# A change to a kernel

A Trainium2 kernel in Tile. Each change is traced through the code before it is run; then its result is given, and at the end why.

## The inputs

From the reference program:

~~~python
D_MODEL = 1024
BATCH = 1
SEQ = 2048
DEPTH = 2
N_A_LAYERS = DEPTH // 2
N_B_LAYERS = DEPTH - N_A_LAYERS
HEAD_DIM = 128
GDN_HEADS = D_MODEL // HEAD_DIM
GDN_DK = HEAD_DIM
GDN_DV = HEAD_DIM
GDN_WIDTH = GDN_HEADS * HEAD_DIM
CONV_K = 4
CHUNK = 64
FOX_HEADS = D_MODEL // HEAD_DIM
FOX_WIDTH = FOX_HEADS * HEAD_DIM
Q_BLOCK = 128
EPS = 1e-6
kernel_name = "yoco_gdn_fox_hybrid"
_drawn_inputs = setup_inputs
def setup_inputs(seed: int = 0) -> dict:
    key = jax.random.key(seed)
    ks = jax.random.split(key, 24)
    D, W, H = D_MODEL, GDN_WIDTH, GDN_HEADS
    nA, nB = N_A_LAYERS, N_B_LAYERS
    def nrm(k, shape, fan_in):
        return jax.random.normal(k, shape, jnp.float32) * (fan_in ** -0.5)
    def gain(k, shape):
        return 1.0 + 0.05 * jax.random.normal(k, shape, jnp.float32)
    dt = jnp.exp(jax.random.uniform(ks[5], (nA, H), jnp.float32, math.log(1e-3), math.log(1e-1)))
    return {
        "x": jax.random.normal(ks[0], (BATCH, SEQ, D), jnp.float32),
        "gdn_pre_norm": gain(ks[1], (nA, D)),
        "gdn_w_in": nrm(ks[2], (nA, D, 4 * W + 2 * H), D),
        "gdn_conv_w": nrm(ks[3], (nA, CONV_K, 3 * W), CONV_K),
        "gdn_a_log": jnp.log(jax.random.uniform(ks[4], (nA, H), jnp.float32, 1.0, 16.0)),
        "gdn_dt_bias": dt + jnp.log(-jnp.expm1(-dt)),
        "gdn_o_norm": gain(ks[6], (nA, GDN_DV)),
        "gdn_w_out": nrm(ks[7], (nA, W, D), W),
        "gdn_post_norm": gain(ks[8], (nA, D)),
        "kv_norm": gain(ks[9], (D,)),
        "kv_w": nrm(ks[10], (D, 2 * FOX_WIDTH + FOX_HEADS), D),
        "kv_forget_bias": 1.0 + 0.5 * jax.random.normal(ks[11], (FOX_HEADS,), jnp.float32),
        "kv_k_norm": gain(ks[12], (HEAD_DIM,)),
        "fox_pre_norm": gain(ks[13], (nB, D)),
        "fox_w_in": nrm(ks[14], (nB, D, 2 * FOX_WIDTH), D),
        "fox_q_norm": gain(ks[15], (nB, HEAD_DIM)),
        "fox_w_out": nrm(ks[16], (nB, FOX_WIDTH, D), FOX_WIDTH),
        "fox_post_norm": gain(ks[17], (nB, D)),
    }
def setup_inputs(seed=0):
    import zlib
    import numpy as np
    out = dict(_drawn_inputs(seed))
    spreads = {}
    factors = {'kv_k_norm': 3.379, 'fox_q_norm': 3.12}
    for name, (base, spread) in spreads.items():
        noise = np.random.default_rng([zlib.crc32(name.encode()), seed]).standard_normal(out[name].shape)
        drawn = base * np.exp(spread * noise) if base else spread * noise
        out[name] = __import__('jax').numpy.asarray(drawn.astype(out[name].dtype))
    for name, factor in factors.items():
        out[name] = (out[name] * factor).astype(out[name].dtype)
    return out
~~~

## The kernel

This version passes the check below. Parts that the changes do not touch are left out, as marked.

~~~python
import math
from contextlib import ExitStack
import concourse.bass as bass
import concourse.tile as tile
from concourse import mybir
from concourse.masks import make_identity
from concourse._compat import with_exitstack
F32 = mybir.dt.float32
F32R = mybir.dt.float32r
BF16 = mybir.dt.bfloat16
I32 = mybir.dt.int32
AF = mybir.ActivationFunctionType
# ... lines 13 to 15 left out
P = 128
L = 2048
D = 1024
H = 8
KT = D // P
EPS = 1e-6
# ... lines 22 to 26 left out
C_KVN = 105
C_FPN = 113
# ... lines 29 to 34 left out
def setup(k, ins):
# ... lines 36 to 61 left out
    k.cols = cp.tile([P, P], F32, name="cols")
    with k.tc.tile_pool(name="ps0", bufs=1, space=PSUM) as pp:
        pt = pp.tile([P, P], F32, name="pt0")
        nc.tensor.transpose(out=pt, in_=rows, identity=k.ident)
        nc.vector.tensor_copy(k.cols, pt)
    sp.close()
    k.hon = cp.tile([P, 1], F32, name="hon")
    nc.vector.tensor_scalar(out=k.hon, in0=k.cols[:, C_ON:C_ON + 1], scalar1=0.5, scalar2=None, op0=ALU.mult)
    k.qns = cp.tile([P, 1], F32, name="qns")
    nc.vector.tensor_scalar(out=k.qns, in0=k.cols[:, C_QN:C_QN + 1], scalar1=SCALE, scalar2=None, op0=ALU.mult)
def softplus(k, pool, t, shape, nm):
# ... lines 73 to 78 left out
    nc.scalar.activation(e, a, AF.Exp, scale=-1.0)
    u = tl("u")
    nc.vector.tensor_scalar(out=u, in0=e, scalar1=1.0, scalar2=None, op0=ALU.add)
# ... lines 82 to 87 left out
    nc.vector.tensor_tensor(out=d, in0=d, in1=z, op=ALU.add)
# ... lines 89 to 91 left out
    nc.vector.tensor_tensor(out=r, in0=r, in1=z, op=ALU.add)
    nc.vector.tensor_tensor(out=r, in0=r, in1=e, op=ALU.mult)
    sp = tl("o")
    nc.vector.scalar_tensor_tensor(out=sp, in0=t, scalar=0.0, in1=r, op0=ALU.max, op1=ALU.add)
    return sp
def rsqrt(k, out, x, n):
    k.nc.gpsimd.tensor_tensor(out=out, in0=x, in1=k.mhalf[:, :n], op=ALU.pow)
# ... lines 99 to 106 left out
def gdn(k, ins, oT_d, chain, proj_, after_proj, wg_d):
    nc, tc = k.nc, k.tc
    NQ, TB, CH = 4, 512, 4
    G = 2
    U = G * CH
    def pool(st, name, bufs, side, **kw):
        return st.enter_context(tc.tile_pool(name=name, bufs=bufs, side=side, **kw))
# ... lines 114 to 117 left out
    p1 = pool(proj_, "gp1", 1, "right")
    p2 = pool(proj_, "gp2", 2, "right")
# ... lines 120 to 123 left out
    wab = p1.tile([P, KT, P], F32R, name="wab")
    wab_f = p1.tile([P, KT, 16], F32, name="wab_f")
    wz = p1.tile([P, P], F32, name="wab_z")
    nc.gpsimd.memset(wz, 0.0)
    nc.gpsimd.tensor_copy(wab, wz.unsqueeze(1).to_broadcast([P, KT, P]))
    nc.sync.dma_start(wab_f, w_in[:, 4 * D:4 * D + 16].rearrange("(t p) c -> p t c", p=P))
    nc.scalar.copy(wab[:, :, 0:16], wab_f)
    nc.vector.tensor_tensor(out=wab[:, :, 16:32], in0=wab_f, in1=f(wab[:, :, 0:16]), op=ALU.subtract)
    dtb = p1.tile([P, H], F32, name="dtb")
    nc.sync.dma_start(dtb, ins["gdn_dt_bias"].to_broadcast([P, H]))
    alog = p1.tile([P, H], F32, name="alog")
    nc.sync.dma_start(alog, ins["gdn_a_log"].to_broadcast([P, H]))
    negA = p1.tile([P, H], F32, name="negA")
    nc.scalar.activation(negA, alog, AF.Exp)
    nc.vector.tensor_scalar(out=negA, in0=negA, scalar1=-1.0, scalar2=None, op0=ALU.mult)
    halo = p1.tile([P, 24, 3], F32, name="halo")
# ... lines 140 to 144 left out
    NB = 4 * U
    NG = P // NB
    NS = 32 // NG
    unit = c1.tile([P, NS, 32], F32, name="unit")
    nc.gpsimd.memset(unit, 0.0)
    for cg in range(NG):
        un = unit[cg * NB:(cg + 1) * NB]
        nc.gpsimd.affine_select(out=un, in_=un, pattern=[[-NG, NS], [1, 32]], compare_op=ALU.not_equal,
                                fill=1.0, base=-cg, channel_multiplier=0)
# ... lines 154 to 162 stand in the diff
        wn, base, col = (("kv_w", 0, C_KVN), ("fox_w_in", 0, C_FPN), ("kv_w", D, C_KVN), ("fox_w_in", D, C_FPN))[i]
# ... lines 164 to 171 stand in the diff
        nc.sync.dma_start(w_d[ct, 0], f(wh))
        nc.sync.dma_start(w_d[ct, 1], f(wl))
    def bc(ap, n):
        return ap.unsqueeze(1).to_broadcast([ap.shape[0], n, ap.shape[-1]])
    def prep(qt):
        t0 = qt * TB
        q_ = f"q{qt}"
        xts = []
        xss = p2.tile([P, 4], F32, tag="xss", name=f"xss_{q_}")
        for tt in range(4):
            xt = p2.tile([P, D], F32, tag="x", bufs=4, name=f"x_{q_}_{tt}")
            with tc.high_priority() if qt == 0 else ExitStack():
                nc.sync.dma_start(xt, x[t0 + tt * P:t0 + (tt + 1) * P, :])
            junk = p1.tile([P, D], BF16, tag="junk", name=f"jx_{q_}_{tt}")
            nc.scalar.activation(junk, xt, AF.Square, accum_out=xss[:, tt:tt + 1])
            xts.append(xt)
        if qt == 0:
            for ct, pool_, tag, shape in ((H, c1, "Ai", [P, 32, 32]), (0, c2, "attn", [P, U, P])):
                wr = pool_.tile(shape, F32, tag=tag, name=f"wr0_{ct}").rearrange("p a b -> p (a b)")
                first[ct] = wr = wr.rearrange("p (t c) -> p t c", c=P)
                nc.sync.dma_start(wr, w_in[:, ct * P:(ct + 1) * P].rearrange("(t p) c -> p t c", p=P))
        xrs = p2.tile([P, 4], F32, tag="xrs", name=f"xrs_{q_}")
        step = 1 if qt == 0 else 4
        for tt in range(0, 4, step):
            some = slice(tt, tt + step)
            nc.vector.tensor_scalar(out=xss[:, some], in0=xss[:, some], scalar1=1.0 / D, scalar2=EPS, op0=ALU.mult,
                                    op1=ALU.add)
            rsqrt(k, xrs[:, some], xss[:, some], step)
        for tt in range(4):
            nc.vector.tensor_scalar(out=xts[tt], in0=xts[tt], scalar1=xrs[:, tt:tt + 1], scalar2=None, op0=ALU.mult)
        xh = [p1.tile([P, TB], F32R, tag="xh", bufs=10, name=f"xh_{q_}_{kt}") for kt in range(KT)]
        xl = [p1.tile([P, TB], F32R, tag="xl", bufs=10, name=f"xl_{q_}_{kt}") for kt in range(KT)]
        def turn(kt):
            pt = pm.tile([P, TB], F32, tag="tr", name=f"ptx_{q_}_{kt}")
            for tt in range(4):
                nc.tensor.transpose(out=pt[:, tt * P:(tt + 1) * P], in_=xts[tt][:, kt * P:(kt + 1) * P],
                                    identity=k.ident)
            g = k.cols[:, C_PRE + kt:C_PRE + kt + 1]
            nc.scalar.activation(xh[kt], pt, AF.Copy, scale=g)
            nc.vector.scalar_tensor_tensor(out=xl[kt], in0=pt, scalar=g, in1=f(xh[kt]),
                                           op0=ALU.mult, op1=ALU.subtract)
        def decay():
# ... lines 214 to 217 left out
            abT = p1.tile([32, TB], F32, tag="abT", name=f"abT_{q_}")
# ... lines 219 to 222 left out
            ab2 = p1.tile([P, CH, 32], F32, tag="ab2", name=f"ab2_{q_}")
            nc.vector.tensor_copy(ab2, pab2)
            ta = p1.tile([P, CH, H], F32, tag="ta", name=f"ta_{q_}")
            nc.vector.tensor_tensor(out=ta, in0=ab2[:, :, 0:8], in1=ab2[:, :, 16:24], op=ALU.add)
            nc.vector.tensor_tensor(out=ta, in0=ta, in1=bc(dtb, CH), op=ALU.add)
            sp = softplus(k, p1, ta, [P, CH, H], q_)
# ... lines 229 to 231 left out
            nc.vector.tensor_tensor(out=beta, in0=ab2[:, :, 8:16], in1=ab2[:, :, 24:32], op=ALU.add)
            nc.scalar.activation(beta, beta, AF.Exp, scale=-1.0)
            nc.vector.tensor_scalar(out=beta, in0=beta, scalar1=1.0, scalar2=None, op0=ALU.add)
# ... lines 235 to 243 left out
            gc = p1.tile([P, 3, CH, H], F32, tag="gc", name=f"gc_{q_}")
# ... lines 245 to 252 left out
        if qt > 0:
            for kt in range(KT):
                turn(kt)
            return [xh, xl, *decay()]
        state = [xh, xl]
        turns.extend((lambda kt=kt: turn(kt)) for kt in range(KT))
        turns.append(lambda: state.extend(decay()))
        return state
    def project(qt, hg, state, tiles):
# ... lines 262 to 270 left out
        def wsplit(col, nm):
            ct = col // P
# ... lines 273 to 279 left out
            if ct in first:
                wr = first.pop(ct)
            else:
                wr = p2.tile([P, D], F32, tag="x", bufs=4, name=f"wr_{nm}").rearrange("p (t c) -> p t c", c=P)
                nc.sync.dma_start(wr, w_in[:, col:col + P].rearrange("(t p) c -> p t c", p=P))
            nc.scalar.copy(wh, wr)
            for i in range(0, KT, 2):
                nc.gpsimd.tensor_tensor(out=wl[:, i:i + 2], in0=wr[:, i:i + 2], in1=f(wh[:, i:i + 2]), op=ALU.subtract)
            kept.append((ct, wh, wl))
# ... lines 289 to 291 left out
        def proj(col, nm):
            wh, wl = wsplit(col, nm)
            pp = pm.tile([P, TB], F32, tag="mm", name=f"pp_{nm}")
            if turns:
                turns.pop(0)()
            for kt in range(KT):
                if len(turns) > 1:
                    turns.pop(0)()
                mm3(nc, pp, wh[:, kt, :], wl[:, kt, :], xh[kt], xl[kt], kt == 0, kt == KT - 1)
                if kt == 6 and len(pend) > 1:
                    pend.pop(0)()
                yield
            if turns:
                turns.pop(0)()
            return pp
        def decays(h, E):
            rg = p1.tile([P, 2, CH, P], F32R, tag="rg", name=f"rg_{q_}_{h}")
            for i, gg in enumerate(state[3:5]):
                nc.gpsimd.tensor_tensor(out=rg[:, i], in0=bc(k.tri, CH),
                                        in1=f(gg[:, :, h:h + 1]).to_broadcast([P, CH, P]), op=ALU.mult)
# ... lines 312 to 318 left out
        for hl in range(G):
# ... lines 320 to 324 left out
            kqs.append(kq)
            vRs.append(vR)
            kds.append(kd)
# ... lines 328 to 330 left out
            else:
                late.append(lambda: decays(0, E))
# ... lines 333 to 335 left out
            for kind in (1, 0, 2):
                ct = kind * H + h
                nm = f"{q_}_{ct}"
                pp = yield from proj(ct * P, nm)
                if len(late) > 0:
                    late.pop(0)()
                beta, eg = state[2], state[5]
                def tail(h=h, hl=hl, us=us, kq=kq, vR=vR, kd=kd, E=E, ssn=ssn, rn=rn, vs=vs, kind=kind, ct=ct, nm=nm, pp=pp):
# ... lines 344 to 347 left out
                    cw = [k.cols[:, C_CONV + j * 24 + ct:C_CONV + j * 24 + ct + 1] for j in range(4)]
                    acc = p2.tile([P, TB], F32, tag="acc", name=f"acc_{nm}")
                    nc.scalar.activation(acc, pp, AF.Copy, scale=cw[3])
                    for j in range(3):
                        nc.vector.scalar_tensor_tensor(out=acc, in0=cx[:, j:j + TB], scalar=cw[j], in1=acc,
                                                       op0=ALU.mult, op1=ALU.add)
                    th = p2.tile([P, TB], F32, tag="th", bufs=3, name=f"th_{nm}")
                    nc.scalar.activation(th, acc, AF.Tanh, scale=0.5)
                    if kind == 2:
                        src = th.rearrange("p (c t) -> p c t", t=P)
                    else:
                        src = kq[:, :, 1 - kind, :]
                    nc.vector.scalar_tensor_tensor(out=src, in0=th.rearrange("p (c t) -> p c t", t=P), scalar=1.0,
                                                   in1=acc.rearrange("p (c t) -> p c t", t=P),
                                                   op0=ALU.add, op1=ALU.mult)
                    def rest():
# ... lines 364 to 366 left out
                        if kind < 2:
                            for c in range(CH):
                                junk = p2.tile([P, P], BF16, tag="junk2", name=f"j_{nm}_{c}")
                                nc.scalar.activation(junk, pt[:, c, :], AF.Square, accum_out=ssn[:, kind, c:c + 1])
                        if kind == 1:
                            for c in range(CH):
                                nc.scalar.activation(kd[:, c, :], pt[:, c, :], AF.Copy,
                                                     scale=eg[:, 2, c, h:h + 1])
                        if kind == 0:
                            nc.vector.tensor_scalar(out=ssn, in0=ssn, scalar1=4.0 * EPS, scalar2=None, op0=ALU.add)
# ... lines 377 to 402 left out
        for hl in range(G):
# ... lines 404 to 407 left out
            th = p2.tile([P, TB], F32, tag="th", bufs=3, name=f"thz_{q_}_{h}")
# ... lines 409 to 412 left out
    def finish(qt, hg, state, tiles):
# ... lines 414 to 452 left out
        py = ps.tile([P, U, 32], F32, tag="sc", name=f"py_{gn}")
# ... lines 454 to 480 left out
        for c in range(CH):
# ... lines 482 to 491 left out
            for hl in range(G):
# ... lines 493 to 495 left out
                with tc.high_priority():
                    nc.vector.scalar_tensor_tensor(out=R, in0=pas[hl][:, 0, :], scalar=neg[:, c, h:h + 1],
                                                   in1=vRs[hl][:, c, :], op0=ALU.mult, op1=ALU.add)
                Rs.append(R)
                o1 = c2.tile([P, P], F32, tag="o1", bufs=3, name=f"o1_{un}")
                nc.scalar.activation(o1, pas[hl][:, 1, :], AF.Copy, scale=eg[:, 0, c, h:h + 1])
                os_.append(o1)
            yield W_B
            ws = []
            for hl in range(G):
# ... lines 506 to 508 left out
                with tc.high_priority():
                    nc.scalar.activation(w, pas[hl][:, 2, :], AF.Copy, scale=brk2[:, u:u + 1])
                ws.append(w)
            yield W_C
# ... lines 513 to 516 left out
            for hl in range(G):
# ... lines 518 to 520 left out
                with tc.high_priority():
                    nc.vector.scalar_tensor_tensor(out=S[:, h, :], in0=S[:, h, :], scalar=eg[:, 1, c, h:h + 1],
                                                   in1=pas[hl][:, 3, :], op0=ALU.mult, op1=ALU.add)
                nc.vector.tensor_tensor(out=vR[:, c, :], in0=pas[hl][:, 0, :], in1=os_[hl], op=ALU.add)
                junk = c2.tile([P, P], BF16, tag="junk3", name=f"jo_{gn}_{u}")
                nc.scalar.activation(junk, vR[:, c, :], AF.Square, accum_out=sso[:, u:u + 1])
        with tc.high_priority():
            s1 = c1.tile([P, U], F32, tag="s1", name=f"s1_{gn}")
            nc.vector.tensor_tensor(out=s1, in0=rq, in1=rq, op=ALU.mult)
            nc.vector.scalar_tensor_tensor(out=s1, in0=s1, scalar=1.0 / P, in1=sso, op0=ALU.mult, op1=ALU.mult)
            nc.vector.tensor_scalar(out=s1, in0=s1, scalar1=EPS, scalar2=None, op0=ALU.add)
            s2 = c1.tile([P, U], F32, tag="s2", name=f"s2_{gn}")
            rsqrt(k, s2, s1, U)
            nc.vector.tensor_tensor(out=s2, in0=s2, in1=rq, op=ALU.mult)
        for hl in range(G):
            yield W_OUT if hl == 0 else W_OUT2
# ... lines 537 to 549 left out
    pend = []
    state = prep(0)
    sides = []
    for qt in range(NQ):
        for hg in range(H // G):
# ... lines 555 to 565 left out
            sides.append([0, finish(qt, hg, cur, tiles[0])])
# ... lines 567 to 569 left out
def weave(main, sides, to_end=False):
    n = 0
    while to_end or sides:
        if next(main, main) is main:
            break
        n += 1
        for s in list(sides):
            if s[0]:
                s[0] -= 1
            else:
                s[0] = next(s[1], -1)
# ... lines 581 to 583 left out
class Wout:
    def __init__(self, k, nm, oT_d, st, side, raw=None):
        self.k, self.nm, self.oT = k, nm, oT_d
        self.p2 = st.enter_context(k.tc.tile_pool(name=nm + "2", bufs=2, side=side))
        self.raw = raw or (lambda name: self.p2.tile([P, D], F32, tag="wr", bufs=3, name=name))
        self.two = []
    def open2(self, st, side):
        tc, nm = self.k.tc, self.nm
        self.p1 = st.enter_context(tc.tile_pool(name=nm + "1", bufs=1, side=side))
        self.py = st.enter_context(tc.tile_pool(name=nm + "y", bufs=2, side=side))
        self.pm = st.enter_context(tc.tile_pool(name=nm + "m", bufs=4, side=side, space=PSUM))
    def weights(self, w, post, ahead=()):
        k, nm, p1 = self.k, self.nm, self.p1
        nc = k.nc
        self.wh, self.wl = [t[0] for t in ahead], [t[1] for t in ahead]
        for kt in range(len(ahead), KT):
            wr = self.raw(f"{nm}wr{kt}")
            nc.sync.dma_start(wr, w[kt * P:(kt + 1) * P, :])
            wh = p1.tile([P, D], F32R, name=f"{nm}wh{kt}")
            wl = p1.tile([P, D], F32R, name=f"{nm}wl{kt}")
            split(k, wh, wl, wr)
            self.wh.append((wh[:, 0:512], wh[:, 512:D]))
            self.wl.append((wl[:, 0:512], wl[:, 512:D]))
            if kt < 2:
                self.two.append(self.load(kt))
        self.pb = p1.tile([P, D], F32, name=nm + "pb")
        nc.sync.dma_start(self.pb, post.to_broadcast([P, D]))
    def load(self, tt):
        k, p2, nc = self.k, self.p2, self.k.nc
        n = f"{self.nm}_{tt}"
        orr = self.raw("or" + n).rearrange("p (t c) -> p t c", c=P)
        nc.sync.dma_start(orr, self.oT[:, :, tt * P:(tt + 1) * P].rearrange("h p t -> p h t"))
        oh = p2.tile([P, KT, P], F32R, tag="oh", name="oh" + n)
        ol = p2.tile([P, KT, P], F32R, tag="ol", name="ol" + n)
        split(k, oh, ol, orr)
        return oh, ol
    def run(self, res, out, rstd=None):
        k, nm, py, wh, wl, pb = self.k, self.nm, self.py, self.wh, self.wl, self.pb
        nc = k.nc
        def sums(tt):
            return [self.pm.tile([P, 512], F32, tag="mm", name=f"pp{nm}_{tt}_{hf}") for hf in range(2)]
        def product(tile_, kt, hf):
            (oh, ol), pps = tile_
            mm3(nc, pps[hf], oh[:, kt], ol[:, kt], wh[kt][hf], wl[kt][hf], kt == 0, kt == KT - 1)
        def finish(tt, pps):
            n = f"{nm}_{tt}"
            rows = slice(tt * P, (tt + 1) * P)
            xr = py.tile([P, D], F32, tag="xr", name="xr" + n)
            nc.sync.dma_start(xr, res[rows, :])
            ss = py.tile([P, 2], F32, tag="ss", name="ss" + n)
            y = py.tile([P, D], F32, tag="y", name="y" + n)
            for hf in range(2):
                cs = slice(hf * 512, hf * 512 + 512)
                nc.scalar.activation(y[:, cs], pps[hf], AF.Square, accum_out=ss[:, hf:hf + 1])
            s1 = py.tile([P, 1], F32, tag="s1", name="s1" + n)
            nc.vector.tensor_tensor(out=s1, in0=ss[:, 0:1], in1=ss[:, 1:2], op=ALU.add)
            nc.vector.tensor_scalar(out=s1, in0=s1, scalar1=1.0 / D, scalar2=EPS, op0=ALU.mult, op1=ALU.add)
            rs = py.tile([P, 1], F32, tag="rs", name="rs" + n)
            rsqrt(k, rs, s1, 1)
            for hf in range(2):
                cs = slice(hf * 512, hf * 512 + 512)
                nc.vector.scalar_tensor_tensor(out=y[:, cs], in0=pps[hf], scalar=rs, in1=pb[:, cs],
                                               op0=ALU.mult, op1=ALU.mult)
                add = nc.gpsimd if tt < L // P - 1 or rstd is not None else nc.vector
                add.tensor_tensor(out=y[:, cs], in0=y[:, cs], in1=xr[:, cs], op=ALU.add)
                nc.sync.dma_start(out[rows, cs], y[:, cs])
            if rstd is not None:
                for hf in range(2):
                    nc.scalar.activation(xr[:, hf * 512:hf * 512 + 512], y[:, hf * 512:hf * 512 + 512], AF.Square,
                                         accum_out=ss[:, hf:hf + 1])
                nc.vector.tensor_tensor(out=s1, in0=ss[:, 0:1], in1=ss[:, 1:2], op=ALU.add)
                nc.vector.tensor_scalar(out=s1, in0=s1, scalar1=1.0 / D, scalar2=EPS, op0=ALU.mult, op1=ALU.add)
                rsqrt(k, rstd[:, tt:tt + 1], s1, 1)
        early = 5
        two = [(self.two[tt], sums(tt)) for tt in range(2)]
        for kt in range(early):
            for t in two:
                for hf in range(2):
                    product(t, kt, hf)
                    yield
        for tt in range(L // P):
            t = two[tt] if tt < 2 else (self.load(tt), sums(tt))
            for hf in range(2):
                for kt in range(early if tt < 2 else 0, KT):
                    product(t, kt, hf)
                    yield
            if tt > 0:
                finish(*last)
            last = (tt, t[1])
        finish(*last)
PRODUCTS = ("P1", "P6", "P7", "P5", "P2", "P4", "P3")
class Shared:
    KINDS = ("k", "q", "v", "z")
    BLOCKS = (((0, 0), (1, 1)), ((2, 2), (3, 0), (4, 1)), ((5, 2), (6, 0), (7, 1)))
    def __init__(self, k, ins, dram, wg_d, st):
        tc = k.tc
        self.k, self.ins, self.wg = k, ins, wg_d
        self.kT, self.qT, self.v, self.z, self.c = dram
        self.a1 = st.enter_context(tc.tile_pool(name="sA", bufs=1, side="left"))
        self.p1 = st.enter_context(tc.tile_pool(name="s1", bufs=1, side="left"))
        self.p2 = st.enter_context(tc.tile_pool(name="s2", bufs=2, side="left"))
        self.ph = st.enter_context(tc.tile_pool(name="sh", bufs=2, side="left", space=PSUM))
        self.rows = {}
        self.quads = {}
    def open2(self, st):
        tc = self.k.tc
        def pool(name, bufs, **kw):
            return st.enter_context(tc.tile_pool(name=name, bufs=bufs, side="right", **kw))
        self.rw = pool("tw", 3)
        self.tt = pool("tt", 1)
        self.rg = pool("tg", 3)
        self.a2 = pool("tA", 1)
        self.q1 = pool("t1", 1)
        self.q2 = pool("t2", 2)
        self.py = pool("ty", 3, space=PSUM)
        self.px = pool("tx", 3, space=PSUM)
    def prep(self, p, slot, h_d):
# ... lines 701 to 710 stand in the diff
                for j in range(4):
                    kt = kg * 4 + j
# ... lines 713 to 718 stand in the diff
            hi = pool.tile([P, 4, P], F32R, tag=f"h{name}_{slot}", name=f"h{name}_{p}")
            lo = pool.tile([P, 4, P], F32R, tag=f"l{name}_{slot}", name=f"l{name}_{p}")
            split(k, hi, lo, src)
            self.rows[name, slot] = hi, lo
        def both(out, a, b, op):
            nc.gpsimd.tensor_tensor(out=out, in0=a, in1=b, op=op)
        s1 = p2.tile([P, 4, P], F32, tag="s1", name=f"s1_{p}")
        both(s1, q[1, 0], q[1, 1], ALU.add)
        parts(q[0, 0], "P1")
        yield
        both(q[1, 0], q[0, 0], q[1, 0], ALU.subtract)
        both(q[0, 0], s1, q[0, 0], ALU.subtract)
        parts(q[0, 0], "P6")
        yield
        parts(q[1, 0], "P7")
        yield
        parts(s1, "P5")
        yield
        parts(q[0, 1], "P2")
        yield
        parts(q[1, 1], "P4")
        yield
        both(q[0, 1], q[0, 1], q[0, 0], ALU.subtract)
        parts(q[0, 1], "P3")
        yield
# ... lines 744 to 753 stand in the diff
            nc.vector.tensor_scalar(out=wr[:, kt], in0=wr[:, kt], scalar1=k.cols[:, C_KVN + kt:C_KVN + kt + 1],
                                    scalar2=None, op0=ALU.mult)
# ... lines 756 to 762 stand in the diff
        pf = self.ph.tile([P, 4, P], F32, tag="tr", name=f"pf{p}")
        for i, terms in enumerate(((("P1", 0), ("P2", 4)), (("P5", 0), ("P4", 8)))):
            for j, (name, w0) in enumerate(terms):
                for kt in range(4):
                    for n, part in enumerate(self.rows[name, slot]):
                        nc.tensor.matmul(pf[:, i], self.wf[:, w0 + kt], part[:, kt], start=i + j + kt + n == 0,
                                         stop=j + kt + n == 5, skip_group_check=True)
        fT = q1.tile([32, 2, P], F32, tag="fT", name=f"fT{p}")
        nc.vector.tensor_copy(fT, pf[0:32, 0:2])
        yield
        pf2 = self.ph.tile([P, 4, P], F32, tag="tr", name=f"pg{p}")
        for i in range(2):
            nc.tensor.transpose(out=pf2[:, i, 0:32], in_=fT[:, i], identity=k.ident[0:32, 0:32])
        f2 = q1.tile([P, 2, 2 * H], F32, tag="f2", name=f"f2{p}")
        nc.vector.tensor_copy(f2, pf2[:, 0:2, 0:2 * H])
        nc.vector.tensor_tensor(out=self.t[:, 2 * p:2 * p + 2], in0=f2[:, :, 0:H], in1=f2[:, :, H:2 * H], op=ALU.add)
    def raw(self, g):
        kind, j = g % 8 // 2, g % 2
        for hf in range(2):
            w = self.rw.tile([P, 4, 2, 256], F32, tag="w", name=f"w{g}_{hf}")
            self.k.nc.sync.dma_start(w.rearrange("p t a b -> p t (a b)"),
                                     self.wg[kind, hf * 4:hf * 4 + 4, :, j * 512:j * 512 + 512].rearrange("t p c -> p t c"))
            self.quads[g, hf] = w
    def sums(self, g, i):
# ... lines 787 to 790 left out
        t = T[g, f"T{i}"] = T[g, "T2"] if i == 4 else self.tt.tile([P, 4, 256], F32, tag=f"T{i}", name=f"T{g}_{i}")
# ... lines 792 to 801 left out
    def run(self, h_d):
        k, q2 = self.k, self.q2
        nc = k.nc
        NG = 8 * len(self.BLOCKS)
        work = [(g, name) for g in range(NG) for name in PRODUCTS]
        ready = []
        ahead = 2
        pend = []
        def tick():
            for e in list(pend):
                e[0] -= 1
                if e[0] < 0:
                    pend.remove(e)
                    e[1]()
        self.raw(0)
        for i in (1, 2, 3):
# ... lines 818 to 824 stand in the diff
            pairs = self.BLOCKS[b]
            pi = n % 7
            if pi == 0:
                cc, one, X, Y = {}, {}, {}, {}
                if g + 1 < NG:
                    self.raw(g + 1)
                self.sums(g, 4)
            if g + 1 < NG and pi in (2, 4, 5):
                self.sums(g + 1, {2: 1, 4: 2, 5: 3}[pi])
            if n + ahead < len(work):
                ready.append(self.columns(*work[n + ahead]))
            bh, bl = ready.pop(0)
            for p, slot in pairs:
                ah, al = self.rows[name, slot]
                nm = f"{g}_{p}"
                if name == "P1":
# ... lines 841 to 847 stand in the diff
                first = name in ("P1", "P7")
                last = name in ("P2", "P6", "P4", "P3")
                for kt in range(4):
                    for j, (a, w) in enumerate(((ah, bh), (ah, bl), (al, bh))):
                        nc.tensor.matmul(R, a[:, kt], w[:, kt], start=first and kt + j == 0,
                                         stop=last and kt + j == 5, skip_group_check=True)
                if name != "P1":
                    c = cc[p]
                    c11, c12, c21, c22 = (c[:, i, j * 256:j * 256 + 256] for i in range(2) for j in range(2))
# ... lines 857 to 859 left out
                    nc.scalar.copy(c11, R)
                else:
                    dst, src = {"P6": (c12, one[p]), "P7": (c21, c12), "P5": (c22, c21), "P4": (c21, c12), "P3": (c12, c12)}[name]
                    nc.vector.tensor_tensor(out=dst, in0=src, in1=R, op=ALU.add)
                if name == "P3":
                    self.finish(g, p, c, pend)
                tick()
            if b + 1 < len(self.BLOCKS):
                nxt = self.BLOCKS[b + 1]
# ... lines 869 to 892 stand in the diff
            if g == NG - 2 and pi == 6:
                self.gates()
        while pend:
            tick()
    def finish(self, g, p, c, pend):
        k, q2 = self.k, self.q2
        nc = k.nc
        kind, j = self.KINDS[g % 8 // 2], g % 2
        n = f"{g}_{p}"
# ... lines 902 to 915 stand in the diff
                pt = self.ph.tile([P, 4, P], F32, tag="tr", name=f"ptr{n}_{hh}")
                for i in range(4):
                    h, t = i // 2, i % 2
                    nc.tensor.transpose(out=pt[:, i], in_=c8[:, 4 * t + 2 * hh + h], identity=k.ident)
                kt_ = q2.tile([P, 2, 256], F32, tag="kt", name=f"kt{n}_{hh}")
                nc.scalar.activation(kt_.rearrange("p a b -> p (a b)"), pt.rearrange("p a b -> p (a b)"), AF.Copy,
# ... lines 922 to 934 stand in the diff
        k, t = self.k, self.t
        nc = k.nc
        NT = L // P
        class Slices:
            def __init__(s):
                s.n = 0
            def tile(s, shape, dt, tag=None, name=None):
                if s.n == 0:
                    s.big = self.rw.tile([P, 4, 2, 256], F32, tag="w", name="small").rearrange("p t a b -> p (t a b)")
                w = 1
                for e in shape[1:]:
                    w *= e
                ap = s.big[:, s.n * P:s.n * P + w]
                s.n += (w + P - 1) // P
                return ap if len(shape) == 2 else ap.rearrange("p (a b) -> p a b", b=shape[2])
        pool = Slices()
        fb = self.q1.tile([P, H], F32, name="fb")
        nc.sync.dma_start(fb, self.ins["kv_forget_bias"].rearrange("(a h) -> a h", a=1).to_broadcast([P, H]))
        nc.vector.tensor_tensor(out=t, in0=t, in1=fb.unsqueeze(1).to_broadcast([P, NT, H]), op=ALU.add)
# ... lines 954 to 959 left out
        cc = pool.tile([P, 2 * NT, H], F32).rearrange("p (k a) b -> p k a b", k=2)
        nc.vector.tensor_copy(cc.rearrange("p k a b -> p k (a b)"), pc[:, 0:2])
        car = pool.tile([P, NT, H], F32)
        nc.vector.memset(car[:, 0], 0.0)
        for tt in range(1, NT):
            nc.vector.tensor_tensor(out=car[:, tt], in0=car[:, tt - 1], in1=cc[:, 1, tt - 1], op=ALU.add)
        cn = pool.tile([P, H, NT], F32)
        nc.vector.tensor_tensor(out=cn.rearrange("p h t -> p t h"), in0=car, in1=cc[:, 0], op=ALU.add)
# ... lines 968 to 972 left out
class Attention:
# ... lines 974 to 976 left out
    def run(self, dram, oT_d, stl, str_, w_out, then):
# ... lines 978 to 980 left out
        NT = L // P
        p1 = stl.enter_context(tc.tile_pool(name="a1", bufs=1, side="left"))
        p2 = stl.enter_context(tc.tile_pool(name="a2", bufs=2, side="left"))
# ... lines 984 to 988 left out
        self.raw = lambda name: p2.tile([P, 2, D], F32, tag="cd", name=name)[:, 0]
        def ahead():
# ... lines 991 to 995 left out
            for kt in range(KT):
                if kt % 2 == 0:
                    wr = p2.tile([P, 2, D], F32, tag="cd", name=f"wra{kt}")
                    nc.sync.dma_start(wr, w_out[kt * P:(kt + 2) * P, :].rearrange("(t p) c -> p t c", p=P))
                if kt < 2:
                    hl = []
                    for j in (2 * kt, 2 * kt + 1):
                        t = p1.tile([P, 1024 + P * (j + 1)], F32R, tag=f"s2_{j}", name=f"wb{kt}_{j}")
                        hl.append((t[:, 0:512], t[:, 512:D]))
                elif kt == 2:
                    hl = [[half(p1, f"s1_{2 * i + j}", 512 + P * (2 * i + j + 1)) for j in range(2)] for i in range(2)]
# ... lines 1007 to 1012 left out
                else:
                    t = pa.tile([P, L], F32R, tag="cb", bufs=1, name="wb7")
                    hl = [(t[:, i:i + 512], t[:, i + 512:i + D]) for i in (0, D)]
                if kt > 0:
                    with behind():
                        for hf in range(2):
                            split(k, *todo[hf], nc.gpsimd if hf else None)
                todo = [(hl[0][hf], hl[1][hf], wr[:, kt % 2, hf * 512:hf * 512 + 512]) for hf in range(2)]
                self.ahead.append(hl)
                yield
            with behind():
                for hf in range(2):
                    split(k, *todo[hf], nc.gpsimd if hf else None)
            yield
# ... lines 1027 to 1037 left out
        def raw_split(t, h, b):
            hi = pa.tile([P, 512], F32R, tag=t + "h", bufs=A_KV[t], name=f"{t}h{h}_{b}")
            lo = pa.tile([P, 512], F32R, tag=t + "l", bufs=A_KV[t], name=f"{t}l{h}_{b}")
            with behind():
                split(k, hi, lo, raws.pop((t, h, b)), nc.vector if (t, b) == ("k", 1) or h == 0 and t == "k" else nc.gpsimd)
            (keys if t == "k" else vals)[h, b] = hi, lo
        def load_c(h):
            cbs[h] = pa.tile([P, L], F32, tag="cb", bufs=1, name=f"cb{h}")
            nc.sync.dma_start(cbs[h], c_d[h:h + 1, :].to_broadcast([P, L]))
        def group_load(h, g):
# ... lines 1048 to 1053 left out
            else:
                cd = cds[h, g] = p2.tile([P, L], F32, tag="cd", name="cd" + n)
# ... lines 1056 to 1058 left out
            else:
                nc.gpsimd.tensor_tensor(out=cd[:, 0:W], in0=cbs[h][:, 0:W],
                                        in1=cbs[h][:, g * 512:g * 512 + 1].to_broadcast([P, W]), op=ALU.subtract)
        def group_split(h, g):
            qh = pa.tile([P, 512], F32R, tag="qh", name=f"qh{h}_{g}")
            ql = pa.tile([P, 512], F32R, tag="ql", name=f"ql{h}_{g}")
            with behind():
                split(k, qh, ql, raws.pop(("q", h, g)), nc.vector if g == 1 or h == 0 else nc.gpsimd)
# ... lines 1067 to 1078 left out
        def scores():
# ... lines 1080 to 1085 left out
            for i, (h, g) in enumerate(order):
                nxt = order[i + 1] if i + 1 < len(order) else None
                n = f"{h}_{g}"
                qh, ql, cm = qs.pop((h, g))
# ... lines 1090 to 1093 left out
                for ii in range(4):
                    n2 = f"{n}_{ii}"
                    w = (ii + 1) * P
                    s = p1.tile([P, g * 512 + w], F32, tag=f"s{g}_{ii}", name="s" + n2)
# ... lines 1098 to 1117 left out
                    for j in range(g + 1):
# ... lines 1119 to 1124 left out
                        nc.vector.tensor_tensor_reduce(out=s[:, ks], in0=pp[:, 0:wj],
                                                       in1=cd[:, ks] if j < g else cm[:, 0:w], scale=1.0,
                                                       scalar=NEG if j == 0 else mx[:, j - 1:j], op0=ALU.add,
                                                       op1=ALU.max, accum_out=mx[:, j:j + 1])
                        if j < g:
                            yield
                    nm = p2.tile([P, 1], F32, tag="nm", name="nm" + n2)
# ... lines 1132 to 1134 left out
                    mark.append(e.ins)
                    Ps.append(s)
                    cm = cmn
                    yield
        def weights(h, g, j):
# ... lines 1140 to 1149 left out
            mark.append(split(k, ph[:, cs], pl[:, cs], pt[:, cs]))
# ... lines 1151 to 1154 left out
        def gate(h, g):
            n = f"{h}_{g}"
            zr = zs.pop((h, g))
# ... lines 1158 to 1170 left out
        for i in range(A_LEAD):
            next(sc)
# ... lines 1173 to 1182 left out
        for i, (h, g, j) in enumerate(steps):
            next(sc, None)
            if i + A_AHEAD < len(steps):
                ws.append(weights(*steps[i + A_AHEAD]))
# ... lines 1187 to 1197 left out
            if i > len(steps) - A_LEAD and (i - len(steps) + A_LEAD) % 2 == 1:
                next(out_w, None)
# ... lines 1200 to 1216 left out
def tile_yoco(ctx, tc, *args):
# ... lines 1218 to 1221 left out
    k.cp = ctx.enter_context(tc.tile_pool(name="const", bufs=1, side="left"))
    dp = ctx.enter_context(tc.tile_pool(name="dram", bufs=1, space=DRAM))
    setup(k, ins)
    oT = dp.tile([H, P, L], F32, name="oT_d")
    h_d = dp.tile([L, D], F32, name="h_d")
    wg_d = dp.tile([4, KT, P, D], F32, name="wg_d")
    dram = (dp.tile([H, P, L], F32, name="kT_d"), dp.tile([H, P, L], F32, name="qT_d"), dp.tile([L, D], F32, name="v_d"),
            dp.tile([L, D], F32, name="z_d"), dp.tile([H, L], F32, name="c_d"))
    o2 = dp.tile([H, P, L], F32, name="o2_d")
    chain, proj_, wo, sa, ar, sb, al, ar2, wf, wf2 = (ExitStack() for _ in range(10))
    w1 = []
    def open_w1():
        w1.append(Wout(k, "wg", oT, wo, "right"))
        w1[0].open2(wo, "right")
    sides = gdn(k, ins, oT, chain, proj_, open_w1, wg_d)
    w1[0].weights(ins["gdn_w_out"][0], ins["gdn_post_norm"])
    k.hrs = k.cp.tile([P, L // P], F32, name="hrs")
    steps = w1[0].run(ins["x"][0], h_d, k.hrs)
# ... lines 1240 to 1248 stand in the diff
            ready.pop(0)
            next(parts)
    for _ in parts:
        pass
    wo.close()
    sh.open2(sb)
    sh.run(h_d)
    sb.close()
# ... lines 1257 to 1259 left out
    def load_w2(at):
        if not w2:
            w2.append(Wout(k, "wf", o2, wf, "left", at.raw))
        w2[0].two.append(w2[0].load(len(w2[0].two)))
# ... lines 1264 to 1268 left out
    for _ in w2.run(h_d, out[0]):
# ... lines 1270 to 1272 left out
    wf.close()
# ... lines 1274 to 1277 left out
_OUTS = [((1, L, D), "float32")]
def kernel(**inputs):
# ... lines 1280 to 1286 left out
    for name in _INS:
        a = _np.ascontiguousarray(inputs[name])
        arrays[f"in_{name}_dram"] = a
        args.append(nc.dram_tensor(f"in_{name}_dram", a.shape, _mybir.dt.from_np(a.dtype), kind="ExternalInput").ap())
    for i, (shape, dtype) in enumerate(_OUTS):
        dt = _mybir.dt.from_np(_np.dtype(dtype))
        args.append(nc.dram_tensor(f"out_{i}_dram", shape, dt, kind="ExternalOutput").ap())
# ... lines 1294 to 1297 left out
~~~

## The check

Each version is built for the chip and then run in the instruction-level simulator with its race detector on. The run must end, and the outputs must be finite and agree with the reference within bounds. A version can fail by a data race, a semaphore race, a deadlock, NaN or inf, wrong values, a read of memory that it has not written, or a refusal by the build. The simulator fills memory that was never written with NaN and refuses most reads of bytes that still belong to an earlier tile. Tile gives a tile its slot at its first write; tiles of one tag take their slots in the order in which the code first writes them, while other ready work may be reordered; a deadlock over slots is found when the kernel is built.

## Change 1, to the kernel above

~~~diff
--- before.py
+++ after.py
@@ -154,9 +154,14 @@
     w_d = pool(chain, "gwd", 1, "left", space=DRAM).tile([32, 2, P, KT, P], F32, name="w_d")
     kept = []
     gained = [(i, kt) for i in range(4) for kt in range(KT)]
-    count = [0]
+    count = [1]
+    loaded = []
     def gain():
         count[0] += 1
+        if count[0] % 3 == 1 and loaded:
+            i, kt, wr, col = loaded.pop(0)
+            nc.scalar.activation(wr, wr, AF.Copy, scale=k.cols[:, col + kt:col + kt + 1])
+            nc.sync.dma_start(wg_d[i, kt], wr)
         if count[0] % 3 or not gained:
             return
         i, kt = gained.pop(0)
@@ -164,8 +169,7 @@
         w = ins[wn] if wn == "kv_w" else ins[wn][0]
         wr = p2.tile([P, D], F32, tag="x", bufs=4, name=f"wgr{i}_{kt}")
         nc.sync.dma_start(wr, w[kt * P:(kt + 1) * P, base:base + D])
-        nc.scalar.activation(wr, wr, AF.Copy, scale=k.cols[:, col + kt:col + kt + 1])
-        nc.sync.dma_start(wg_d[i, kt], wr)
+        loaded.append((i, kt, wr, col))
     turns, first = [], {}
     def keep():
         ct, wh, wl = kept.pop(0)
@@ -701,10 +705,14 @@
         k, p1, p2 = self.k, self.p1, self.p2
         nc = k.nc
         q = {}
+        def load(tt):
+            ht = p2.tile([P, D], F32, tag="ht", bufs=1, name=f"ht{tt}")
+            nc.sync.dma_start(ht, h_d[tt * P:(tt + 1) * P, :])
+            return ht
+        ht = load(2 * p)
+        yield
         for i in range(2):
             tt = 2 * p + i
-            ht = p2.tile([P, D], F32, tag="ht", bufs=1, name=f"ht{tt}")
-            nc.sync.dma_start(ht, h_d[tt * P:(tt + 1) * P, :])
             nc.vector.tensor_scalar(out=ht, in0=ht, scalar1=k.hrs[:, tt:tt + 1], scalar2=None, op0=ALU.mult)
             for kg in range(2):
                 pt = self.ph.tile([P, 4, P], F32, tag="tr", name=f"pth{tt}_{kg}")
@@ -713,6 +721,8 @@
                     nc.tensor.transpose(out=pt[:, j, :], in_=ht[:, kt * P:(kt + 1) * P], identity=k.ident)
                 q[i, kg] = p2.tile([P, 4, P], F32, tag=f"q{i}{kg}", name=f"q{p}_{i}{kg}")
                 nc.scalar.copy(q[i, kg], pt)
+                if (i, kg) == (0, 1):
+                    ht = load(2 * p + 1)
                 yield
         pool = self.a2 if slot == 2 else self.a1
         def parts(src, name):
@@ -744,10 +754,10 @@
     def forget_weights(self):
         k = self.k
         nc = k.nc
-        self.wf = self.q1.tile([P, 12, P], F32R, name="wf")
-        wz = self.q2.tile([P, 2, 512], F32, tag="cc", bufs=4, name="wfz")
-        nc.gpsimd.memset(wz[:, 0, 0:P], 0.0)
-        nc.gpsimd.tensor_copy(self.wf, wz[:, 0, 0:P].unsqueeze(1).to_broadcast([P, 12, P]))
+        self.wf = self.p1.tile([P, 12, P], F32R, name="wf")
+        wz = self.p2.tile([P, 4, P], F32, tag="s1", name="wfz")
+        nc.gpsimd.memset(wz[:, 0], 0.0)
+        nc.gpsimd.tensor_copy(self.wf, wz[:, 0].unsqueeze(1).to_broadcast([P, 12, P]))
         wr = wz[:, 1, 0:12 * H].rearrange("p (t h) -> p t h", h=H)
         nc.sync.dma_start(wr[:, 0:KT], self.ins["kv_w"][:, 2 * D:2 * D + H].rearrange("(t p) c -> p t c", p=P))
         for kt in range(KT):
@@ -756,7 +766,7 @@
         nc.vector.tensor_tensor(out=wr[:, KT:12], in0=wr[:, 4:KT], in1=wr[:, 0:4], op=ALU.subtract)
         nc.scalar.copy(self.wf[:, :, 0:H], wr)
         nc.vector.tensor_tensor(out=self.wf[:, :, H:2 * H], in0=wr, in1=f(self.wf[:, :, 0:H]), op=ALU.subtract)
-        self.t = self.q1.tile([P, L // P, H], F32, name="ft")
+        self.t = self.p1.tile([P, L // P, H], F32, name="ft")
     def forget(self, p, slot):
         k, q1 = self.k, self.q1
         nc = k.nc
@@ -818,7 +828,9 @@
             self.sums(0, i)
         for n in range(ahead):
             ready.append(self.columns(*work[n]))
-        self.forget_weights()
+        gates = [self.forget(*pair) for pair in self.BLOCKS[0]]
+        for x in gates + gates:
+            next(x, None)
         later = []
         for n, (g, name) in enumerate(work):
             b, gi = g // 8, g % 8
@@ -841,7 +853,7 @@
                     X[p] = self.px.tile([P, 2, 256], F32, tag="X", name=f"X{nm}")
                     one[p] = self.rg.tile([P, 256], F32, tag="one", name=f"one{nm}")
                 elif name == "P6":
-                    cc[p] = q2.tile([P, 2, 512], F32, tag="cc", bufs=4, name=f"cc{nm}")
+                    cc[p] = q2.tile([P, 2, 512], F32, tag="cc", bufs=5, name=f"cc{nm}")
                 elif name == "P7":
                     Y[p] = self.py.tile([P, 2, 256], F32, tag="Y", name=f"Y{nm}")
                 R = X[p][:, int(name == "P6")] if name in ("P1", "P6", "P2") else Y[p][:, int(name in ("P5", "P3"))]
@@ -869,24 +881,24 @@
                 if b == 0:
                     if gi == 1 and pi == 0:
                         later = [self.prep(*nxt[0], h_d)]
-                    if gi == 1:
-                        next(later[0], None)
-                    if gi == 2:
+                    if gi in (1, 2):
                         next(later[0], None)
                     soon = nxt[1:]
                 else:
                     soon = nxt
                 if gi == 5 and pi == 0:
                     later = [self.prep(p, s, h_d) for p, s in soon]
-                if gi in (5, 6) and pi < 4:
+                if gi in (5, 6) and pi < 5:
                     next(later[gi - 5])
                 if gi == 7:
                     for x in later[:2]:
                         next(x, None)
+                    if pi == 4 and len(later) > 2:
+                        next(later[2])
                     if pi == 6 and len(later) > 2:
                         for _ in range(4 + 7):
                             next(later[2])
-            if gi in (1, 3) and pi in (0, 2, 4) and pi // 2 < len(pairs) and gi == 1:
+            if b and gi == 1 and pi in (0, 2, 4):
                 fg = self.forget(*pairs[pi // 2])
                 next(fg)
                 pend.append([3, lambda fg=fg: next(fg, None)])
@@ -902,14 +914,22 @@
         flat = c.rearrange("p a b -> p (a b)")
         if kind in "kq":
             c8 = flat.rearrange("p (a d) -> p a d", d=P)
-            sq = self.q1.tile([P, 8, P], F32, tag="sq", name="sq" + n)
-            nc.scalar.activation(sq, c8, AF.Square)
-            ss = q2.tile([P, 8], F32, tag="kss", name="kss" + n)
-            nc.vector.tensor_reduce(out=ss, in_=sq, axis=mybir.AxisListType.X, op=ALU.add)
-            nc.vector.tensor_scalar(out=ss, in0=ss, scalar1=1.0 / P, scalar2=EPS, op0=ALU.mult, op1=ALU.add)
-            rs = q2.tile([P, 8], F32, tag="krs", name="krs" + n)
-            rsqrt(k, rs, ss, 8)
-            nc.vector.tensor_tensor(out=c8, in0=c8, in1=rs.unsqueeze(2).to_broadcast([P, 8, P]), op=ALU.mult)
+            ss = q2.tile([P, 8], F32, tag="kss", bufs=4, name="kss" + n)
+            rs = q2.tile([P, 8], F32, tag="krs", bufs=4, name="krs" + n)
+            def squares(hf):
+                sq = self.q1.tile([P, 4, P], F32, tag="sq", name=f"sq{n}_{hf}")
+                nc.scalar.activation(sq, c8[:, 4 * hf:4 * hf + 4], AF.Square)
+                nc.vector.tensor_reduce(out=ss[:, 4 * hf:4 * hf + 4], in_=sq, axis=mybir.AxisListType.X, op=ALU.add)
+            def root():
+                squares(1)
+                nc.vector.tensor_scalar(out=ss, in0=ss, scalar1=1.0 / P, scalar2=EPS, op0=ALU.mult, op1=ALU.add)
+                rsqrt(k, rs, ss, 8)
+            def norm():
+                for i in range(8):
+                    nc.scalar.activation(c8[:, i], c8[:, i], AF.Copy, scale=rs[:, i:i + 1])
+            squares(0)
+            pend.append([1, root])
+            pend.append([4, norm])
             gain = k.cols[:, C_KN:C_KN + 1] if kind == "k" else k.qns
             dst = self.kT if kind == "k" else self.qT
             def turn(hh):
@@ -922,13 +942,14 @@
                                      scale=gain)
                 h0 = 4 * j + 2 * hh
                 nc.sync.dma_start(dst[h0:h0 + 2, :, p * 256:p * 256 + 256].rearrange("h p t -> p h t"), kt_)
-            pend.append([5, lambda: turn(0)])
-            pend.append([6, lambda: turn(1)])
+            pend.append([6, lambda: turn(0)])
+            pend.append([7, lambda: turn(1)])
             return
         if kind == "z":
-            th = self.q1.tile([P, 8, P], F32, tag="sq", name="th" + n).rearrange("p a d -> p (a d)")
-            nc.scalar.activation(th, flat, AF.Tanh, scale=0.5)
-            nc.vector.scalar_tensor_tensor(out=flat, in0=th, scalar=1.0, in1=flat, op0=ALU.add, op1=ALU.mult)
+            for t in range(2):
+                th = self.q1.tile([P, 4, P], F32, tag="sq", name=f"th{n}_{t}").rearrange("p a d -> p (a d)")
+                nc.scalar.activation(th, c[:, t], AF.Tanh, scale=0.5)
+                nc.vector.scalar_tensor_tensor(out=c[:, t], in0=th, scalar=1.0, in1=c[:, t], op0=ALU.add, op1=ALU.mult)
         dst = self.v if kind == "v" else self.z
         nc.sync.dma_start(dst[p * 256:p * 256 + 256, j * 512:j * 512 + 512].rearrange("(t p) c -> p t c", p=P), c)
     def gates(self):
@@ -1240,9 +1261,11 @@
     done = weave(steps, sides)
     chain.close()
     sh = Shared(k, ins, dram, wg_d, sa)
+    sh.forget_weights()
     parts = (x for p, slot in sh.BLOCKS[0] for x in sh.prep(p, slot, h_d))
     ready = [2 * KT * (i + H_LAG) + j * KT for i in range(4) for j in range(2)]
-    ready = ready[0:4] + [ready[3] + 8 + 2 * i for i in range(7)] + ready[4:8] + [ready[7] + 8 + 2 * i for i in range(7)]
+    ready = [r for i in (0, 4) for r in [ready[i + 2] - 6] + [ready[i + 2] + 4 * j for j in range(4)]
+             + [ready[i + 2] + 24 + 2 * j for j in range(7)]]
     for _ in steps:
         done += 1
         if ready and done >= ready[0]:
~~~

### Trace

1. The diff, in order.
- `gain`: `count` starts at 1. The scale and the store to `wg_d` move one call later through `loaded` (tag "x", 4 slots).
- `Shared.prep`: `load`, an extra first yield, and the second row tile prefetched after (0,1) (tag "ht", 1 slot).
- `forget_weights`: `wf` and `ft` move to `p1`; `wz` takes tag "s1" of `p2`.
- `run`: block 0's `forget` runs before the loop. "cc" goes from 4 to 5 slots, and the counts of `later` change.
- `finish`: "sq" is halved, and root and norm are deferred through `pend`. "kss" and "krs" get 4 slots, the delays become 6 and 7, and z works in halves.
- The caller: `forget_weights` comes earlier, and there is a new `ready` list.

2. `gain`. Call 1 gives count 2, call 2 gives 3 and loads (0,0), and call 3 gives 4 with 4 % 3 == 1, so (0,0) is scaled and stored. The 32nd load falls at count 96, which is call 95; its store falls at count 97, which is call 96. Does this need more calls than before? The old count reached 96 at call 96, so the number is the same. The call sites are left out, but the passing code already needed 96 calls.

3. Slots of "x". Between load and scale `wr` stays live. If `prep` writes four x tiles in that window, the fourth takes the slot of `wr`. Is that a cycle? The late `activation(wr, wr, ...)` depends only on its own load and `k.cols`, and the store depends on that, so both can be issued ahead of the blocked load. It is not a cycle.

4. Yields of `prep`. One after the load, four for (i, kg), and seven for the products make 12. The caller's list has 1 + 4 + 7 = 12 per pair, 24 for two pairs, and `next(parts)` never runs off the end. In `run`, b = 0, gi 1 and 2 give 14 nexts with a default. For gi 5 and 6, `pi < 5` gives 5 nexts, so both row tiles are turned; gi 7 gives seven more, so pi 0 emits P1 and pi 6 emits P3, each after that step's products have read the old rows. `later[2]` gets 1 + 11 = 12. Its load at gi 7, pi 4 finds "ht" no longer used by `later[0]` or `later[1]`.

5. The scale and transposes of tile 2p+1. `ht = load(2p + 1)` is written after the last transposes of tile 2p, so the single slot turns over in code order, and i = 1 scales with `k.hrs[:, 2p+1]`. The index is right.

6. Could a load of `h_d` now be written before its store? In `Wout.run`, 20 + 6 + 6 yields precede `finish(0)`, so it is emitted on step 33, and `finish(1)` on step 49. The old list loaded tile 0 at `ready[0]` = 16·H_LAG at the earliest and tile 1 at `ready[2]` = 16·(1 + H_LAG) at the earliest. The new one loads tile 0 at `ready[2] - 6` at the earliest, which is 10 later, and tile 1 at `ready[2] + 4` at the earliest. The list is not sorted: `ready[2] + 36` is followed by `ready[6] - 6` = `ready[2] + 26`. One pop per step then drains the overdue entries, so at the earliest tile 2 loads at about `ready[2] + 37` (formerly `ready[2] + 16`) and tile 3 at about +39 (formerly +32). No load is earlier than before, nor are the reads of the `hrs` columns.

7. `forget_weights`. `wz` is [P, 4, P]; `wz[:, 0]` is zeroed and broadcast to [P, 12, P]. `wz[:, 1, 0:96]` holds 12 × 8, inside 128. Columns 0:KT come from the DMA, KT:12 from a subtraction, so nothing unwritten is read. It is the first "s1" tile; `s1_0` takes the other slot and `s1_1` waits for readers of `wfz`, all already written in the code. `self.wf` and `self.t` are in `p1`, which exists from `__init__`. The name `ft` is distinct from the tag "fT" in `q1`.

8. `for x in gates + gates` runs g0, g1, g0, g1. `fT` has one slot, and `fT1` is first written in the code before the transposes that read `fT0`. Is that a deadlock? "tr" has two slots: `pf0`, `pf1`, `pg0`, `pg1` in that order. `pg0` needs the slot of `pf0`, freed by the copy to `fT0`. So the `pg0` transposes can go ahead, free `fT0`, and let `fT1` be copied, which frees `pf1` for `pg1`. No edge leads from `pg0` back to `fT1`, since `pf1`'s matmuls only write their own bank. The chain resolves because other ready work may pass the blocked copy.

9. Data for that early `forget`. It reads rows P1, P2, P5 and P4 of slots 0 and 1, written by the 24 prep parts, which `for _ in parts` completes before `sh.run`. Blocks 1 and 2 use `b and gi == 1` with three pairs at pi 0, 2 and 4. All eight p fill `self.t` before `gates()` at g = NG - 2.

10. `finish` for k and q. A delay d fires on tick d + 1, the first tick coming right after the call: root on 2, norm on 5, turns on 7 and 8. `squares(0)` fills `ss[:, 0:4]` and `root` fills 4:8 before scaling the whole. `norm` reads `rs` afterwards, and `turn` reads `c8` after that. Each closure holds that call's own `ss`, `rs` and `c8`. "sq" is written and consumed within each call of `squares`, so one slot suffices. The Copy with `scale=rs[:, i:i + 1]` is a legal [P, 1] pointer operand by the Trainium skill's page "ScalarE: Activation LUTs", on SBUF in place.

11. "cc" with 5 slots. With three pairs, P3 takes ticks 1 to 3 and the next P1 ticks 4 to 6. P6 for the first pair writes a fourth tile, and for the second a fifth; the first old tile's `turn(1)` fires on tick 8, right after that, so the third new tile gets its slot. Five suffice.

12. z: `c[:, t]` is [P, 512] and `th` is 4·128 = 512 wide. Both halves precede the DMA of `c`.

13. Space. "cc" adds 4096 bytes, "sq" gives back 2048, "kss" and "krs" add 128, and `wf` with `ft` (6656) only changes side. Net growth is 2176 bytes. The right side in `run` shrinks by 4480 while the left grows by 6656. The total needs the constants and `columns`, which are left out, so it cannot be formed. PSUM pools are unchanged: 2 + 3 + 3 banks.

14. Weighing. No fault follows from the printed lines. The riskiest new access is the write of `fT1` over a live `fT0`, closed because `pg0` needs only the bank that the `fT0` copy frees. What remains is the unseen space total. The forecast is a pass.

Verdict before the run: it passes the check (chance of passing: 82 in 100).

### Result

The version passed the check. It also gave the right result on a Trainium2 chip.

## Why change 1 passed

A near version produced NaN or inf:

~~~text
NonfiniteError: wg_d_102 has 65536 nan elements, 25%
~~~

From that version to this one:

~~~diff
--- before.py
+++ after.py
@@ -159,5 +159,5 @@
     def gain():
         count[0] += 1
-        if count[0] % 3 == 2 and loaded:
+        if count[0] % 3 == 1 and loaded:
             i, kt, wr, col = loaded.pop(0)
             nc.scalar.activation(wr, wr, AF.Copy, scale=k.cols[:, col + kt:col + kt + 1])
~~~

The place most easily broken is the last store into `wg_d`. `gain` now scales and stores a tile one call after loading it, so the final tile needs one more call than its load. `count = [1]` pays for that: the loads fall at counts 3, 6, ..., 96, the 32nd in call 95, and `if count[0] % 3 == 1 and loaded:` stores it at count 97, in call 96. The old code, starting at 0, loaded and stored its 32nd tile at count 96, also call 96.

The near version differs only in `% 3 == 2`, which puts the last store at count 98, call 97. Its stores at counts 5, 8, ..., 95 are 31. Its message fits: a read in `raw` covers 4 × 128 × 512 = 262144 elements, and 65536 = 128 × 512 is one `kt` of the four, 25%. Likely that is tile (3, 7), last in `loaded`; the message does not name it. The two runs together imply 96 calls of `gain`, though the call sites are left out.

The rule comes from the code and the message: a deferred store must still find a call that executes it, and the simulator fills DRAM that was never written with NaN. The chip run was also right.

The trace in hindsight. Step 2 decided it: "store falls at count 97, which is call 96", with the correct argument that the old code already needed 96 calls. The call sites it leans on are left out; the near run confirms that no 97th call comes.

Step 6 has a false number: tile 2 "formerly `ready[2] + 16`". The old entry `ready[4]` stood behind `ready[3] + 20`, which is `ready[2] + 28`, so it was overdue and popped at `ready[2] + 29` at the earliest. The earliest step for the load is still later now, by 8.

Step 14 names the `fT1` write as riskiest, while the near version shows the `gain` count to be a place that breaks. The pass settles step 13's unformed space total, for which lines are left out, and the slot order of step 8.

To carry over. When a change moves a store to a later call of a counter-driven function, count the call that runs the last store, and compare it with the number of calls the old code is known to make.
